# A change to a kernel

A Trainium2 kernel in Tile. Each change is traced through the code before it is run; then its result is given, and at the end why.

## The inputs

From the reference program:

~~~python
D_MODEL = 1024
BATCH = 1
SEQ = 256
DEPTH = 2
N_META = 16
N_A_LAYERS = DEPTH // 2
N_B_LAYERS = DEPTH - N_A_LAYERS
CONV_W = 3
N_HEADS = 8
QK_NOPE_DIM = 128
QK_ROPE_DIM = 64
V_DIM = 128
Q_RANK = 384
KV_RANK = 256
ROPE_THETA = 10000.0
Q_BLOCK = 128
N_GROUPS = 8
EXPERTS_PER_GROUP = 8
N_EXPERTS = N_GROUPS * EXPERTS_PER_GROUP
TOP_K_IN_GROUP = 2
D_EXPERT = 256
EXPERT_BLOCK = 128
NORM_EPS = 1e-6
MIX_WIDTH = 2 * D_MODEL
HEAD_DIM = 128
HGRN_WIDTH = MIX_WIDTH // 2
NSA_WIDTH = MIX_WIDTH - HGRN_WIDTH
HGRN_HEADS = HGRN_WIDTH // HEAD_DIM
NSA_HEADS = NSA_WIDTH // HEAD_DIM
NSA_KV_GROUPS = 2
NSA_HEADS_PER_GROUP = NSA_HEADS // NSA_KV_GROUPS
KV_WIDTH = NSA_KV_GROUPS * HEAD_DIM
N_BRANCHES = 3
HGRN_CHUNK = 64
CMP_BLOCK = 32
CMP_STRIDE = 16
SEL_BLOCK = 64
N_SELECT = 16
WINDOW = 512
ROPE_THETA_2 = 500000.0
ROT_DIM = HEAD_DIM // 4
FORCE_SCORE = 1e4
IN_COLS = sum(IN_SPLITS)
_drawn_inputs = setup_inputs
def setup_inputs(seed=0):
    out = dict(first_inputs(seed))
    for name, value in second_inputs(seed + 1).items():
        if name != "x":
            out[name + "_2"] = value
    return out
def setup_inputs(seed=0):
    import zlib
    import numpy as np
    out = dict(_drawn_inputs(seed))
    spreads = {}
    factors = {'kv_norm_g': 6.676,
     'ckv_norm_g': 6.503,
     'cq_norm_g': 8.0,
     'cmp_pos_k_2': 8.0,
     'cmp_b1_k_2': 64.0,
     'cmp_b1_v_2': 8.0}
    for name, (base, spread) in spreads.items():
        noise = np.random.default_rng([zlib.crc32(name.encode()), seed]).standard_normal(out[name].shape)
        drawn = base * np.exp(spread * noise) if base else spread * noise
        out[name] = __import__('jax').numpy.asarray(drawn.astype(out[name].dtype))
    for name, factor in factors.items():
        out[name] = (out[name] * factor).astype(out[name].dtype)
    return out
~~~

## The kernel

This version passes the check below. Parts that the changes do not touch are left out, as marked.

~~~python
from contextlib import ExitStack, contextmanager
from itertools import chain
import numpy as np
import concourse.bass as bass
import concourse.tile as tile
from concourse import mybir
from concourse.bass import ds
F32 = mybir.dt.float32
BF16 = mybir.dt.bfloat16
F32R = mybir.dt.float32r
I32 = mybir.dt.int32
U32 = mybir.dt.uint32
AF = mybir.ActivationFunctionType
ALU = mybir.AluOpType
AX = mybir.AxisListType
PSUM = bass.MemoryType.PSUM
D = 1024
KT = 8
S = 256
META = 16
T = META + S
TILES = ((0, 16), (16, 128), (144, 128))
NE = 64
FE = 256
CAP = 32
BIG = 512
MAXOV = 16
EPS = 1e-6
NEG = -1e30
WSLOT = KT * T
WBUFS = 20
LEVELS = (64, 32, 16, 8, 4, 2)
SPLITS = (("hq", 1024), ("hf", 1024), ("hi", 1024), ("hz", 1024), ("nq", 1024), ("kc", 256), ("vc", 256),
          ("ks", 256), ("vs", 256), ("kw", 256), ("vw", 256), ("ng", 24), ("nz", 1024))
OFF = {}
# ... lines 36 to 39 left out
def const_arrays():
# ... lines 41 to 48 left out
    c1["iota1"] = np.tile(np.arange(1, CAP + 1)[None], (128, 1))
    c1["emask"] = (p[:, None] // CAP == np.arange(4)[None])
    c1["pcol1"] = p[:, None] + np.ones((1, 1))
    c1["iota64"] = np.tile(np.arange(64)[None], (128, 1))
    c1["thr"] = np.tile(CAP * np.arange(1, 9)[None], (128, 1))
    ev, cv = np.meshgrid(np.arange(64), np.arange(1, 9), indexing="ij")
    c1["ovbase"] = np.tile((ev * BIG + cv * CAP).reshape(1, -1), (128, 1))
# ... lines 56 to 74 left out
    c2["cval"] = np.stack([(p >= 31), np.ones(128)], 1)
    half = 16
    inv = f(500000.0) ** (f(-2.0) * np.arange(half, dtype=f) / f(32))
    for nm, pos in (("b", np.arange(S)), ("c", np.minimum(16 * n + 31, S - 1))):
        ang = (pos.astype(f)[:, None] * inv[None, :]).astype(f)
# ... lines 80 to 100 left out
class Builder:
    def __init__(self, tc, a, out, lays, stop=None, dbg=None):
        self.tc, self.nc, self.a, self.out = tc, tc.nc, a, out
        self.lays = lays
        self.stop, self.dbg = stop, dbg
        self.ev = 0
    def wload(self, src, kt, cols):
        w = self.wp.tile([128, WSLOT], F32, name="w", tag="w")
        v = w[:, :kt * cols].rearrange("p (k c) -> p k c", k=kt)
        self.nc.sync.dma_start(out=v, in_=src.rearrange("(k p) c -> p k c", p=128))
        return v
    def wload_flat(self, src):
        w = self.wp.tile([128, WSLOT], F32, name="w", tag="w")[:, :KT * 256]
        self.nc.sync.dma_start(out=w, in_=src)
        return w
    def wload_four(self, src):
        w = self.wp.tile([128, WSLOT], F32, name="w", tag="w")[:, :KT * 256]
        self.nc.sync.dma_start(out=w.rearrange("p (e k m) -> p e k m", e=4, k=2), in_=src)
        return w
    def half(self, name, dt=F32):
        if name in self.halves:
            return self.halves.pop(name)
        w = self.wp.tile([128, WSLOT], dt, name=name, tag="w")
        self.halves[name] = w[:, 1024:2048]
        return w[:, :1024]
    def slot(self, name, n=T, dt=F32):
        w = self.wp.tile([128, WSLOT], dt, name=name, tag="w")
        return w[:, :KT * n].rearrange("p (k t) -> p k t", k=KT)
    def ahead(self, n):
        while self.plan_i < len(self.plan) and len(self.ready) < n:
            self.ready.append(self.plan[self.plan_i]())
            self.plan_i += 1
    def take(self):
        self.ahead(1)
        w = self.ready.pop(0)
        self.taken += 1
        self.ahead(self.depth)
        return w
    def make_plan(self):
        a, P = self.a, []
        kinds = self.kinds = {}
        def dense(src, c0, n, kind=self.split_w, g=None):
            k = src.shape[0] // 128
            P.append(lambda: self.wload(src[:, c0:c0 + n], k, n))
            kinds[len(P) - 1] = lambda w: kind(w, self.vec[g] if g else None)
        def moe(layer, following):
            for q in range(NE // 4):
                if q == NE // 4 - EARLY:
# ... lines 149 to 166 left out
        def first_mla():
            dense(a["w_dkv"], 0, 256, g="kv")
            dense(a["w_dq"][0], 0, 256, g="mix1")
        moe(0, first_mla)
        dense(a["w_dq"][0], 256, 128, g="mix1")
        dense(a["w_dkv"], 256, 64, self.split_rope, "kv")
        for src, i, n in (("ukv", 0, 1024), ("uq", 0, 384), ("uq", 1, 384), ("uq", 2, 384), ("ukv", 1, 1024), ("uq", 3, 384)):
            if src == "ukv":
                dense(a["w_ukv"], n * i, n, g="ckv")
            else:
                dense(a["w_uq"][0], n * i, n, self.split_heads, "cq0")
        for half in range(2):
            for g in range(2):
                dense(a["w_o"][0, 512 * half:512 * half + 512], 512 * g, 512)
        moe(1, lambda: [dense(a["w_in_2"][0], OFF["hq"] + c, 256) for c in (0, 256)])
        for l in range(2):
            for nm, c0, n in ORDER2[l == 0:]:
# ... lines 184 to 187 left out
                else:
                    for c in range(c0, c0 + n, 256):
                        dense(a["w_in_2"][l], OFF[nm] + c, 256)
            for half in range(2):
                for g in range(4):
                    s = a["w_out_2"][l, 1024 * half:1024 * half + 1024]
                    dense(s, 256 * g, 256)
        self.plan, self.plan_i, self.ready, self.halves = P, 0, [], {}
        self.taken, self.parts = 0, []
        self.depth = DEPTH['conv']
        self.nscr = (1, 6)
    def copy(self, out, in_, eng=None, scale=1.0):
        if eng is None:
            self.ev += 1
            eng = "av"[self.ev % 2]
        if eng == "a":
            f = AF.Copy if isinstance(scale, float) else AF.Identity
            self.nc.scalar.activation(out=out, in_=in_, func=f, scale=scale)
        elif isinstance(scale, float):
            self.nc.vector.tensor_copy(out, in_)
        else:
            self.nc.vector.tensor_scalar(out, in_, scale, None, op0=ALU.mult)
    def mm(self, out, lhsT, rhs, start, stop):
        self.nc.tensor.matmul(out, lhsT, rhs, start=start, stop=stop)
    def bank(self, tag="mm"):
        return self.pp.tile([128, 512], F32, name=tag, tag=tag, bufs=self.banks.get(tag))
    def banked(self, name, **tags):
        self.banks = tags
        return self.tc.tile_pool(name=name, bufs=1, space=PSUM)
    def split(self, x, hi, lo, g=None):
        nc = self.nc
        if g is None:
            nc.scalar.activation(out=hi, in_=x, func=AF.Copy)
            self.sub(lo, x, hi)
            return hi, lo
        for k in range(x.shape[1]):
            col, h = g[:, k:k + 1], hi[:, k].bitcast(F32)
            nc.scalar.activation(out=hi[:, k], in_=x[:, k], func=AF.Identity, scale=col)
            nc.vector.scalar_tensor_tensor(lo[:, k], x[:, k], col, h, op0=ALU.mult, op1=ALU.subtract)
        return hi, lo
    def sub(self, lo, x, hi):
        V, h = self.nc.vector, hi.bitcast(F32)
        if len(x.shape) == 3 and x.shape[1] * x.shape[2] >= 1024:
            m = (x.shape[1] + 1) // 2
            for k in (slice(0, m), slice(m, x.shape[1])):
                V.tensor_tensor(out=lo[:, k], in0=x[:, k], in1=h[:, k], op=ALU.subtract)
        else:
            V.tensor_tensor(out=lo, in0=x, in1=h, op=ALU.subtract)
    def presplit(self, n):
        while len(self.parts) < n and self.taken in self.kinds:
            f = self.kinds[self.taken]
            self.parts.append(f(self.take()))
    def take_split(self):
        self.presplit(2)
        return self.parts.pop(0)
    def split_w(self, w, g):
        K, n = w.shape[1], w.shape[2]
        return self.split(w, *[t[:, :K * n].rearrange("p (k c) -> p k c", k=K) for t in self.pair()], g)
    def pair(self):
        return [self.wp.tile([128, WSLOT], F32R, name="w" + x, tag="w") for x in "hl"]
    def split_heads(self, w, g):
        pair = [t[:, :3 * 384].rearrange("p (k c) -> p k c", k=3) for t in self.pair()]
        src = w.rearrange("p k (h c) -> p k h c", c=192)
        for lo, hi, o in ((0, 128, slice(0, 256)), (128, 192, slice(256, 384))):
            self.split(src[:, :, :, lo:hi], *[t[:, :, o].rearrange("p k (h c) -> p k h c", h=2) for t in pair], g)
        return pair
    def split_rope(self, w, g):
        pair = [self.half("wk", F32R).rearrange("p (k j c) -> p k j c", k=KT, j=2) for _ in range(2)]
        for k in range(KT):
            self.copy(w[:, k], w[:, k], "a", g[:, k:k + 1])
        for j in range(2):
            self.split(w, *[t[:, :, j] for t in pair])
        return [t.rearrange("p k j c -> p k (j c)") for t in pair]
    def dense(self, out, w, x, ws, xs=slice(None), start=True, stop=True):
        K = w[0].shape[1]
        for k in range(K):
            for a, (l, r) in enumerate(((w[0], x[0]), (w[0], x[1]), (w[1], x[0]))):
                self.mm(out, l[:, k, ws], r[:, k, xs], start and k == a == 0, stop and k == K - 1 and a == 2)
    def split_x(self, name, src, n, g=None, new=None):
        l, h = self.slot(name, n, F32R), self.slot(name + "h", n, F32R)
        for k in range(KT):
            x = src[:, k]
            if g is not None:
                x = new("nx", [128, n])
                self.nc.vector.tensor_scalar(x, src[:, k], g[:, k:k + 1], None, op0=ALU.mult)
            self.split(x, h[:, k], l[:, k])
        return h, l
    def sumsq(self, new, src, n, g=None):
        nc = self.nc
        acc, last = new("acc", [128, n]), []
        for k in range(KT):
            sq = acc if k == 0 else new("sq", [128, n])
            nc.scalar.activation(out=sq, in_=src[:, k], func=AF.Square, scale=1.0 if g is None else g[:, k:k + 1])
            if k >= KT - 2:
                last.append(sq)
            elif k:
                nc.vector.tensor_add(acc, acc, sq)
        return [acc] + last
    def total(self, terms, n, tag="mm"):
        ps = self.bank(tag)
        for i, t in enumerate(terms):
            self.mm(ps[:, :n], self.ones, t, i == 0, i == len(terms) - 1)
        return ps[:, :n]
    def column(self, row, tiles, pool, name):
        c = pool.tile([128, len(tiles)], F32, name=name, tag=name)
        p = self.bank()
        for i, (t0, n) in enumerate(tiles):
            self.mm(p[:n, i:i + 1], row[:, t0:t0 + n], self.ident[:, 0:1], True, True)
        for i, (t0, n) in enumerate(tiles):
            self.nc.vector.tensor_copy(c[:n, i:i + 1], p[:n, i:i + 1])
        return c
    def scratch(self, pool):
        def maker(tag, bufs):
            return lambda name, shape: pool.tile(shape, F32, name=name, tag=tag, bufs=bufs)
        return maker("big", self.nscr[0]), maker("small", self.nscr[1])
    def rsqrt(self, new, ss, dim, r=None):
        nc, V = self.nc, self.nc.vector
        sh = list(ss.shape)
        ms = new("ms", sh)
        V.tensor_scalar(ms, ss, 1.0 / dim, EPS, op0=ALU.mult, op1=ALU.add)
        r = new("rstd", sh) if r is None else r
        nc.scalar.activation(out=r, in_=ss, func=AF.Ln, scale=1.0 / dim, bias=self.eps[:sh[0]])
        nc.scalar.activation(out=r, in_=r, func=AF.Exp, scale=-0.5)
        V.tensor_mul(ms, ms, r)
        V.scalar_tensor_tensor(ms, ms, -0.5, r, op0=ALU.mult, op1=ALU.mult)
        V.scalar_tensor_tensor(r, ms, 1.5, r, op0=ALU.add, op1=ALU.mult)
        return r
    @contextmanager
    def in_order(self, *engines, after=False):
        traced = self.nc.cur_bb.bb.instructions
        n = len(traced)
        yield
        for e in engines:
            last = [i for i in traced[:n] if i.engine == e.engine][-1:] if after else []
            mine = last + [i for i in traced[n:] if i.engine == e.engine]
            for a, b in zip(mine, mine[1:]):
                self.tc.add_manual_dep(b, a.name, mybir.DependencyInfo(
                    mybir.DependencyClass.NoSync, mybir.DependencyReason.DATA), reason="in_order")
    def exp_ln(self):
        self.tc.keep_in_program_order(self.nc.scalar.preload_act_table_set("natural_log_exp_and_others"))
    def mark(self, label):
        if MARKS is not None:
            MARKS.append((int(self.nc.get_next_instruction_name().split("-")[1]), label))
    def dump(self, name, ap):
        if self.dbg and name in self.dbg:
            self.nc.sync.dma_start(out=self.dbg[name], in_=ap)
    def build(self):
        nc, tc, a = self.nc, self.tc, self.a
        with ExitStack() as st:
# ... lines 337 to 339 left out
            self.wp = st.enter_context(tc.tile_pool(name="wp", bufs=WBUFS))
            with ExitStack() as s1:
                self.start(st, s1)
                self.conv()
                self.dump("h1", self.hT)
                if self.stop == "conv":
                    return
                self.moe(0)
                self.dump("h2", self.hT)
                if self.stop == "moe0":
                    return
                self.mla()
                self.dump("h3", self.hT)
                if self.stop == "mla":
                    return
                self.moe(1)
                self.dump("h4", self.hT)
                if self.stop == "moe1":
                    return
            self.block2()
    def load_consts(self, pool, i):
        c = pool.tile([128, self.a[f"const{i}"].shape[1]], F32, name=f"const{i}")
        self.nc.sync.dma_start(out=c, in_=self.a[f"const{i}"])
        self.c.update({k: c[:, o:o + n] for k, (o, n) in self.lays[i].items()})
    def start(self, st, s1):
        nc, tc, a = self.nc, self.tc, self.a
        self.kp = kp = st.enter_context(tc.tile_pool(name="kp", bufs=1))
        self.cp = cp = s1.enter_context(tc.tile_pool(name="c1", bufs=1))
        self.c, self.vec = {}, {}
        self.mark("load")
        self.exp_ln()
        self.hT = self.slot("hT")
        with self.banked("ldp", mm=4) as self.pp:
            xs = []
            for i, (t0, n) in enumerate(TILES):
                x = self.half("x")
                nc.sync.dma_start(out=x[:n], in_=a["meta_tokens"] if i == 0 else a["x"][0, t0 - META:t0 - META + n])
                xs.append(x[:n])
# ... lines 378 to 380 left out
            self.eps = kp.tile([128, 1], F32, name="eps")
            nc.vector.memset(self.eps, EPS)
            self.three = kp.tile([128, 1], F32, name="three")
            nc.vector.memset(self.three, 1.5)
            self.load_vectors(0, (
                ("mix", a["norm_mix_g"]), ("ffn", a["norm_ffn_g"]), ("conv", a["conv_w"][0, :, 0, :]),
                ("kv", a["kv_norm_g"]), ("fin", a["final_norm_g"]), ("ckv", a["ckv_norm_g"]), ("cq", a["cq_norm_g"])))
            self.ahead(self.depth)
# ... lines 389 to 393 left out
    def load_vectors(self, i, table):
        nc = self.nc
        raw = self.cp.tile([128, 128], F32, name="raw", tag="raw")
        cols = self.kp.tile([128, 128], F32, name=f"vec{i}")
        o = 0
        for name, v in table:
            L = v.shape[0] if len(v.shape) == 2 else 1
# ... lines 401 to 409 left out
    def start_more(self):
# ... lines 411 to 415 left out
        for l in range(2):
            self.gpk.append(cp.tile([128, KT], F32, name=f"gpk{l}"))
            nc.sync.dma_start(out=self.gpk[l], in_=a["norm_ffn_g"][l].rearrange("(p k) -> p k", k=KT))
        self.gg = self.kp.tile([128, KT], F32, name="gg")
# ... lines 420 to 422 left out
        self.ones16 = cp.tile([128, 128], BF16, name="ones16")
        nc.gpsimd.tensor_copy(self.ones16, self.ones)
        self.before16 = cp.tile([128, 128], BF16, name="before16")
        nc.gpsimd.tensor_copy(self.before16, self.c["before"])
    def only2(self, hT):
        nc, tc = self.nc, self.tc
        with ExitStack() as st:
            self.make_plan()
            self.wp = st.enter_context(tc.tile_pool(name="wp", bufs=WBUFS))
# ... lines 432 to 440 left out
    def add_h(self, k, ps, t0=0):
        self.nc.vector.tensor_add(self.hT[:, k, t0:], self.hT[:, k, t0:], ps)
    def conv(self):
        nc, tc, a = self.nc, self.tc, self.a
        V = nc.vector
        self.mark("conv")
        with tc.tile_pool(name="cv", bufs=1) as cp, self.banked("cvp", mm=5, lg=1, tp=2) as self.pp:
            new = self.scratch(cp)[1]
            hn = self.split_x("hn", self.hT, T, self.vec["mix0"], new)
            self.presplit(2)
            cw = [self.vec[f"conv{s}"] for s in range(3)]
            r, r2 = [cp.tile([128, T], F32, name=nm) for nm in ("r", "r2")]
            yh, yl = self.slot("yh", T, F32R), self.slot("yl", T, F32R)
            for g in range(4):
                if g == 1:
                    self.start_more()
                cs = cp.tile([128, 2, T], F32, name="cs", bufs=2)
                z = cp.tile([128, 2, T + 2], F32, name="z", bufs=2)
# ... lines 459 to 490 left out
    def router(self, layer, new, lgt, tpt):
        nc, V, a = self.nc, self.nc.vector, self.a
        self.layer = layer
        self.tiles = TILES[layer:]
# ... lines 495 to 497 left out
        rt = self.cp.tile([128, KT, 72], F32, name="rt", tag="rt")
        nc.scalar.dma_start(out=rt[:, :, 0:8], in_=a["w_grp"][layer].rearrange("(k p) e -> p k e", p=128))
        nc.scalar.dma_start(out=rt[:, :, 8:72], in_=a["w_exp"][layer].rearrange("(k p) e -> p k e", p=128))
        with self.in_order(V, after=True):
            V.tensor_tensor(out=rt, in0=rt, in1=g[:, :, None].to_broadcast([128, KT, 72]), op=ALU.mult)
        self.hp = [[self.half("hp0" if n < 128 else "hp", F32R).rearrange("t (k p) -> t k p", k=KT) for _ in "hl"]
                   for _, n in self.tiles]
        if b0 == 0:
# ... lines 506 to 525 left out
        lgs = self.cp.tile([72, T], F32, name="lgs", tag="lgs")[:, :nT]
        self.copy(lgs, lg[:72, :nT], "a")
        pl = self.bank(tpt)
        self.L = self.cp.tile([128, 3, 72], F32, name="L", tag="L")
# ... lines 530 to 534 left out
        self.ssum = self.cp.tile([128, 3], F32, name="ssum", tag="ssum")
# ... lines 536 to 544 left out
    def by_tile(self, out, p, n):
        nt, first = len(self.tiles), int(self.b0 == 0)
        if first:
            self.nc.vector.tensor_copy(out[:META, 0], p[:META, 0:n])
        self.nc.vector.tensor_copy(out[:, first:nt], p[:, n * first:n * nt].rearrange("p (i c) -> p i c", c=n))
    def token_major(self, quarter, tag="mm"):
        nc, rest = self.nc, []
        for i, (t0, n) in enumerate(self.tiles):
            p = self.bank(tag)
            for q in range(2):
                nc.tensor.transpose(p[:n, 128 * q:128 * q + 128], self.hT[:, 2 * quarter + q, t0:t0 + n], self.ident)
            hi, lo = [t[:n, :, 32 * quarter:32 * quarter + 32].rearrange("t k p -> t p k") for t in self.hp[i]]
            x = p[:n, :256].rearrange("t (p k) -> t p k", k=8)
            nc.scalar.activation(out=hi, in_=x, func=AF.Copy)
            rest.append(lambda lo=lo, x=x, hi=hi: nc.vector.tensor_tensor(out=lo, in0=x, in1=hi.bitcast(F32), op=ALU.subtract))
        return rest
    def route(self, mp, rp):
        nc, c = self.nc, self.c
        V = nc.vector
        def tl(name, shape, dt=F32):
            p = mp if name in ("cm", "code", "counts", "wt", "g5") else rp
            return p.tile(shape, dt, name=name, tag=name)
        with self.in_order(nc.tensor):
            with self.in_order(V):
                chosen = self.choose(mp, tl)
        return chosen[-1], lambda: self.weigh(tl, *chosen[:-1])
    def keep_busy(self, n):
        p = self.bank("idle")
        for i in range(n):
            self.nc.tensor.transpose(p[:, 128 * (i % 4):128 * (i % 4) + 128], self.ident, self.ident)
    def choose(self, mp, tl):
        nc, c = self.nc, self.c
        V = nc.vector
        tiles, b0, nt, nT = self.tiles, self.b0, len(self.tiles), self.nT
        first = int(tiles[0][1] < 128)
        L = self.L[:, :nt]
# ... lines 581 to 589 left out
        V.tensor_copy(gf, gi[:, :, 0:1])
        oh = tl("oh", [128, nt, 8])
        i64 = c["iota64"]
        V.tensor_tensor(out=oh, in0=i64[:, None, 0:8].to_broadcast([128, nt, 8]),
                        in1=gf.to_broadcast([128, nt, 8]), op=ALU.is_equal)
        tmp = tl("tmp8", [128, nt, 8, 8])
        V.tensor_tensor(out=tmp, in0=L[:, :, 8:72].rearrange("p i (g e) -> p i e g", g=8),
                        in1=oh[:, :, None, :].to_broadcast([128, nt, 8, 8]), op=ALU.mult)
        ein = tl("ein", [128, nt, 8])
        V.tensor_reduce(out=ein, in_=tmp, axis=AX.X, op=ALU.add)
# ... lines 600 to 627 left out
    def weigh(self, tl, oh2, asg, cm, L, gm, em):
        nc, c = self.nc, self.c
        V = nc.vector
        tiles, nt, i64 = self.tiles, len(self.tiles), c["iota64"]
# ... lines 632 to 670 left out
    def select(self, mp, j):
        nt = len(self.tiles)
        sel = mp.tile([128, nt, 8 * CAP], F32R, name="sel", bufs=2)
        sh = [128, nt, 8, CAP]
        self.nc.vector.tensor_tensor(out=sel.rearrange("p i (e c) -> p i e c", e=8),
                                     in0=self.cm[:, :, 8 * j:8 * j + 8, None].to_broadcast(sh),
                                     in1=self.c["iota1"][:, None, None, :].to_broadcast(sh), op=ALU.is_equal)
        return sel
    def overflow(self, mp, counts):
        nc, c = self.nc, self.c
        V = nc.vector
        big = self.slot("ovl", 256).rearrange("p k t -> p (k t)")
        fl, rk, scr = [big[:, 512 * i:512 * i + 512] for i in range(3)]
        fl = fl.rearrange("p (e c) -> p e c", e=NE)
# ... lines 685 to 689 left out
        cnt = mp.tile([1, 1], I32, name="cnt")
        V.tensor_copy(cnt, rk[0:1, NE * 8 - 1:NE * 8])
        V.scalar_tensor_tensor(fl2, rk, c["pcol1"], fl2, op0=ALU.is_equal, op1=ALU.mult)
        ov = mp.tile([128, 2], F32, name="ov")
# ... lines 694 to 702 left out
        ovb = mp.tile([128, MAXOV], F32, name="ovb")
        V.tensor_copy(ovb, p[:, :MAXOV])
        ove = mp.tile([1, MAXOV], I32, name="ove")
        V.tensor_copy(ove, p[0:1, MAXOV:2 * MAXOV])
        return cnt, ovb, ove
    def gather(self, sel, nE, tag="pa", eng=None):
        M = CAP * nE
        xg = self.slot("xg", M)
        kb = 2 if nE > 1 else KT
        for k0 in range(0, KT, kb):
            self.gather2(xg, k0, kb, sel, M, tag, eng)
        return xg
    def gather2(self, xg, k0, kb, sel, M, tag, eng):
        p = self.bank(tag)
        for k in range(k0, k0 + kb):
            pairs = [(i, a) for i in range(len(self.tiles)) for a in range(2)]
            for i, a in pairs:
                self.mm(p[:, M * (k - k0):M * (k - k0) + M], self.hp[i][a][:, k], sel[:, i],
                        (i, a) == pairs[0], (i, a) == pairs[-1])
        for k in range(k0, k0 + kb):
            self.copy(xg[:, k], p[:, M * (k - k0):M * (k - k0) + M], eng, self.gpk[self.layer][:, k:k + 1])
    def enter(self, sel, take):
        xg, ws, pg = self.slot("xg", 8 * CAP), take(), self.bank("pg")
        for i in range(KT // 2 + 1):
            if i < KT // 2:
                self.gather2(xg, 2 * i, 2, sel, 8 * CAP, "pa", "a")
            for k in range(2):
                for e in range(4 if i else 0):
                    r = CAP * e
                    self.mm(pg[r:r + CAP, :256], xg[:, 2 * i - 2 + k, r:r + CAP], ws[i - 1][:, 512 * e + 256 * k:512 * e + 256 * k + 256],
                            i == 1 and k == 0, i == KT // 2 and k == 1)
        return xg, pg
    def gate_up(self, mp, xg, o, rcol, take, nE, pg=None):
        nc = self.nc
        M = CAP * nE
        first = int(pg is not None)
        pg = pg if first else self.bank("pg")
        for j in range(first, 2):
            ws = take()
            for k in range(KT):
                for e in range(nE):
                    r = CAP * e
                    self.mm(pg[r:r + CAP, 256 * j:256 * j + 256], xg[:, k, o + r:o + r + CAP], ws[e][:, 256 * k:256 * k + 256],
                            k == 0, k == KT - 1)
        sg = mp.tile([128, 256], F32, name="sg", tag="sg", bufs=2)
        nc.scalar.activation(out=sg[:M], in_=pg[:M, :256], func=AF.Silu, scale=rcol[:M])
        nc.vector.tensor_tensor(out=sg[:M], in0=sg[:M], in1=pg[:M, 256:], op=ALU.mult)
        return sg
    def down(self, mp, sg, selT, gcol, take, nE, by_expert=False):
        nc = self.nc
        M = CAP * nE
        pt = self.bank("pt")
        for c in range(2):
            nc.tensor.transpose(pt[:, M * c:M * c + M], sg[:M, 128 * c:128 * c + 128], self.ident[:M, :M])
        st = mp.tile([128, 2, 128], F32, name="st", tag="st", bufs=2)
        self.copy(st[:, :, :M], pt[:, :2 * M].rearrange("p (c m) -> p c m", c=2), "v")
        pd = [self.bank("pd") for _ in range(2)]
        ws = take()
        order = [(h, c, e) for h in range(2) for c in range(2) for e in range(nE)]
        if by_expert:
            order.sort(key=lambda x: x[2])
        for h, c, e in order:
            self.mm(pd[h][CAP * e:CAP * e + CAP], st[:, c, CAP * e:CAP * e + CAP], ws[e][:, c, 512 * h:512 * h + 512],
                    c == 0, c == 1)
        if nE > 1:
            oh, ol = [self.half("o", F32R) for _ in "hl"]
        else:
            oh, ol = [self.slot("o1" + x, 128, F32R).rearrange("p k c -> p (k c)") for x in "hl"]
        for h in range(2):
            d = slice(512 * h, 512 * h + 512)
            nc.scalar.activation(out=oh[:M, d], in_=pd[h][:M], func=AF.Identity, scale=gcol[:M])
            nc.vector.scalar_tensor_tensor(ol[:M, d], pd[h][:M], gcol[:M], oh[:M, d].bitcast(F32), op0=ALU.mult, op1=ALU.subtract)
        for k in range(KT):
            p = self.bank("pc")
            for a, o in enumerate((oh, ol)):
                self.mm(p[:, :self.nT], o[:M, 128 * k:128 * k + 128], selT, a == 0, a == 1)
            self.add_h(k, p[:, :self.nT], self.b0)
    def moe(self, layer):
        self.mark(f"route{layer}")
        self.depth = DEPTH["moe"] + layer
        self.ahead(self.depth)
        nc, tc, c = self.nc, self.tc, self.c
        V = nc.vector
        with tc.tile_pool(name="mo", bufs=1) as mp:
            NQ = NE // 4
            four = lambda: [self.take() for _ in range(4)]
            with ExitStack() as st:
                with tc.tile_pool(name="rt", bufs=1) as rp:
                    with self.banked("mop", mm=6, idle=1) as self.pp:
                        sel, weigh = self.route(mp, rp)
                    self.mark(f"experts{layer}")
                    self.pp = st.enter_context(self.banked("moq", pa=2, pg=1, pt=1, pd=2, pc=2))
                    self.depth = DEPTH["experts"]
                    with self.in_order(nc.tensor, after=True):
                        xg, pg = self.enter(sel, four)
                    with self.in_order(V, after=True):
                        code, counts = weigh()
                mq = st.enter_context(tc.tile_pool(name="me", bufs=1))
                with self.in_order(nc.scalar, V, after=True):
                    to = self.slots4(mq, sel, 0)
                for q in range(NQ):
                    last = q == NQ - 1
                    if last:
                        self.depth = DEPTH["over"]
                    with self.in_order(nc.scalar, V, after=True):
                        if q % 2 and not last:
                            sel = self.select(mp, (q + 1) // 2)
                        if not last:
                            nto = self.slots4(mq, sel, q + 1)
                        sg = self.gate_up(mq, xg, 128 * (q % 2), to[2], four, 4, None if q else pg)
                        if last:
                            self.exp_ln()
                        if q % 2 and not last:
                            xg = self.gather(sel, 8)
                        self.down(mq, sg, *to[:2], four, 4, last)
                        to = nto
                    if q == NQ - EARLY - 1:
                        self.presplit(2)
                    if q == 1:
                        over = self.overflow(mq, counts)
                    if q == NQ // 2 - 2:
                        self.depth = DEPTH["mid"]
                    if q == NQ // 2 - 1:
                        self.mark(f"over{layer}")
                        self.overflown(mq, layer, code, over)
                        self.depth = DEPTH["experts"]
                        self.mark(f"experts{layer}b")
    def to_slots(self, mp, sel, m, weigh, cols):
        nc, n = self.nc, self.nT
        p = self.bank("pt")
        for i, (t0, nt) in enumerate(self.tiles):
            o = t0 - self.b0
            nc.tensor.transpose(p[:m, o:o + nt], sel[:nt, i].bitcast(F32), self.ident[:nt, :nt])
        weigh(p[:m, T:T + cols])
        s = mp.tile([128, n], F32R, name="selT", bufs=2)
        self.copy(s[:m], p[:m, :n], "a")
        return s[:m], p[:m, T:T + cols]
    def slots4(self, mp, sel, q):
        V = self.nc.vector
        sel = sel[:, :, 128 * (q % 2):128 * (q % 2) + 128]
        def weigh(out):
            for i, (t0, n) in enumerate(self.tiles):
                self.mm(out, sel[:n, i].bitcast(F32), self.g5[:n, i, q], i == 0, i == len(self.tiles) - 1)
        s, w = self.to_slots(mp, sel, 128, weigh, 5)
        g = mp.tile([128, 6], F32, name="gcol", bufs=3)
        V.scalar_tensor_tensor(g[:, 2:6], w[:, 0:4], 1.0, self.c["emask"], op0=ALU.mult, op1=ALU.mult, accum_out=g[:, 0:1])
        V.tensor_copy(g[:, 1:2], w[:, 4:5])
        return s, g[:, 0:1], g[:, 1:2]
    def overflown(self, mp, layer, code, over):
        nc, tc, c = self.nc, self.tc, self.c
        V = nc.vector
        cnt, ovb, ove = over
        nt = len(self.tiles)
        n = nc.values_load(cnt[0:1, 0:1], min_val=0, max_val=MAXOV)
        with tc.For_i(0, n, 1) as it:
            e = nc.sync.value_load(ove[0:1, ds(it, 1)], min_val=0, max_val=NE - 1)
            base = mp.tile([128, 1], F32, name="base")
            V.tensor_copy(base, ovb[:, ds(it, 1)])
            sel = mp.tile([128, nt, CAP], F32R, name="selo")
            V.tensor_tensor(out=sel, in0=self.cm[:, :, 0:CAP], in1=self.cm[:, :, 0:CAP], op=ALU.not_equal)
            parts = [mp.tile([128, nt, CAP], F32, name=f"selo{j}") for j in (1, 2)]
# ... lines 864 to 872 left out
            def weigh(out):
                for i, (t0, m) in enumerate(self.tiles):
                    for j, s in enumerate(parts):
                        self.mm(out[:, 0:1], s[:m, i], self.wt[:m, i, j:j + 1], i == j == 0, i == nt - 1 and j == 1)
                for i, (t0, m) in enumerate(self.tiles):
                    self.mm(out[:, 1:2], sel[:m, i].bitcast(F32), self.wt[:m, i, 2:3], i == 0, i == nt - 1)
            selT, w = self.to_slots(mp, sel, CAP, weigh, 2)
            g = mp.tile([128, 2], F32, name="gcolo")
# ... lines 881 to 883 left out
    def mla(self):
        nc, tc, c = self.nc, self.tc, self.c
        V = nc.vector
        self.mark("mla")
        self.depth = DEPTH["mla"]
        self.nscr = (1, 6)
        with tc.tile_pool(name="ml", bufs=1) as mp, self.banked("mlp", mm=2, A=3, T=2, O=1) as self.pp:
# ... lines 891 to 895 left out
            row = lambda nm: mp.tile([128, T], F32, name=nm)
            r, r2 = row("r"), row("r2")
            c128 = lambda m: slice(128 * m, 128 * m + 128)
            def latent(name, hl, K, cols, t0=0):
                h, l = hl[:, 0], hl[:, 1]
                n = T - t0
                terms, m = [], 0
# ... lines 903 to 919 left out
                return (h, l), f
            two = lambda name, K, n=T: self.slot(name, n, F32R)[:, :2 * K].rearrange("p (i k) t -> p i k t", i=2)
            ckv, rk = latent("ckv", two("ckv", 2), 2, (2,))
            cq, rq = latent("cq", two("cq", 3, S), 3, (2, 1), META)
# ... lines 924 to 926 left out
            kr = mp.tile([128, 1, T], F32, name="kr")
            V.tensor_mul(kr[:, 0], p[:, :T], r)
            self.rope_a(mp, kr, 1, 0)
            rkc = self.column(rk, TILES, mp, "rkc")
            kn = self.slot("kn")
            v = [mp.tile([16, D], F32, name="v0")] + [self.half("v") for _ in range(2)]
            qn = self.slot("qn", S)
            qr = mp.tile([128, 4, S], F32, name="qr")
            oT = self.slot("oT", S, F32R)
            oh = self.slot("oh", S, F32R)
            self.mark("mla_attn")
            def ukv(g):
# ... lines 939 to 952 left out
            def uq(g):
                w = self.take_split()
                for j in range(3):
                    p = self.bank()
                    self.dense(p[:, :S], w, cq, c128(j))
                    V.tensor_mul(qn[:, 2 * g + j] if j < 2 else qr[:, g], p[:, :S], rq)
                    yield
                self.rope_a(mp, qr[:, g:g + 1], 1, META)
                yield
            def wo(half):
                for c in range(2):
                    w = self.take_split()
                    for j in range(4):
                        p = self.bank()
                        self.dense(p[:, :S], w, [t[:, 4 * half:4 * half + 4] for t in (oh, oT)], c128(j))
                        self.add_h(4 * c + j, p[:, :S], META)
                        yield
            def scores(h):
                ro = 64 * (h % 2)
                ps = [self.bank("A"), self.bank("A")]
                out = []
                for i, (t0, n) in enumerate(TILES[1:]):
                    ke = t0 + n
                    p = ps[i][:, :ke]
                    self.mm(p, qn[:, h, t0 - META:t0 - META + n], kn[:, h, :ke], True, False)
                    self.mm(p, qr[ro:ro + 64, h // 2, t0 - META:t0 - META + n], kr[ro:ro + 64, 0, :ke], False, True)
                    out.append(self.softmax(mp, p, c["mask"][:n, 144 - t0:144 - t0 + ke], sc, n, ke))
                return out
            def attend(h, prs):
                ptA, ptB = self.bank("T"), self.bank("T")
                for i, (t0, n) in enumerate(TILES[1:]):
                    pr, sm = prs[i]
                    rc = mp.tile([128, 1], F32, name="rc", bufs=4)
# ... lines 986 to 993 left out
                sB = mp.tile([128, 384], F32, name="sB", bufs=2)
# ... lines 995 to 997 left out
            def pv(h, sA, sB):
                po = self.bank("O")
                hs = slice(128 * h, 128 * h + 128)
                self.mm(po[:, :S], v[0][:, hs], sA, True, False)
                self.mm(po[:, :S], v[1][:, hs], sB[:, :256], False, False)
                self.mm(po[:, 128:S], v[2][:, hs], sB[:, 256:], False, True)
                nc.scalar.activation(out=oh[:, h], in_=po[:, :S], func=AF.Copy)
                V.tensor_tensor(out=oT[:, h], in0=po[:, :S], in1=oh[:, h].bitcast(F32), op=ALU.subtract)
            for g in (ukv(0), uq(0)):
                for _ in g:
# ... lines 1008 to 1034 left out
    def softmax(self, mp, s, mask, sc, n, m):
        nc = self.nc
        small = self.scratch(mp)[1]
        t = small("sm_t", [128, T])
        mx = mp.tile([128, 1], F32, name="sm_m", tag="sm_m", bufs=6)
        nc.vector.tensor_tensor_reduce(out=t[:n, :m], in0=s, in1=mask, scale=-sc, scalar=3e38, op0=ALU.add,
                                       op1=ALU.min, accum_out=mx[:n])
        pr = small("sm_p", [128, T])
        sm = mp.tile([128, 1], F32, name="sm_s", tag="sm_s", bufs=6)
        nc.scalar.activation(out=pr[:n, :m], in_=t[:n, :m], func=AF.Exp, scale=-1.0, bias=mx[:n], accum_out=sm[:n])
        return pr[:n, :m], sm[:n]
    def rope_a(self, mp, x, n, t0):
        V, c = self.nc.vector, self.c
        m = T - t0
        for i in range(n):
            p = self.bank()
            self.mm(p[:, :m], c["perm"], x[:, i], True, True)
            t = self.scratch(mp)[1]("ropet", [128, m])
            V.tensor_mul(t, p[:, :m], c["sina"][:, t0:])
            V.tensor_mul(x[:, i], x[:, i], c["cosa"][:, t0:])
            V.tensor_add(x[:, i], x[:, i], t)
    def act_tile(self, name):
        return self.slot(name, S)
    def scaled(self, out, p, r):
        self.nc.vector.tensor_tensor(out=out, in0=p, in1=r[:, None, :].to_broadcast(list(p.shape)), op=ALU.mult)
    def proj_f(self, n, fn, tag="mm"):
        for c in range(0, n, 256):
            w = self.take_split()
            p = self.bank(tag)
            for j in range(2):
                self.dense(p[:, S * j:S * j + S], w, self.xn, slice(128 * j, 128 * j + 128))
            fn(c // 128, p.rearrange("p (j t) -> p j t", j=2))
            yield
    def proj_t(self, n, fn):
        for c in range(0, n, 256):
            w = self.take_split()
            p = self.bank()
            for b in range(2):
                self.dense(p[:, 256 * b:256 * b + 256], self.xn, w, slice(128 * b, 128 * b + 128))
            fn(c, p.rearrange("p (b c) -> p b c", b=2))
            yield
    def block2(self):
        nc, tc, a = self.nc, self.tc, self.a
        with ExitStack() as st:
            cp = self.bp = st.enter_context(tc.tile_pool(name="c2", bufs=1))
            self.load_consts(cp, 2)
            self.nscr = (2, 6)
            for l in range(2):
                self.layer2(l)
    def lower_bounds(self, cp):
        nc, V = self.nc, self.nc.vector
        t = lambda n: cp.tile([128, KT], F32, name=n)
# ... lines 1087 to 1110 left out
    def layer2(self, l):
        nc, tc, a, c = self.nc, self.tc, self.a, self.c
        V = nc.vector
        self.depth = DEPTH["b2"]
        with tc.tile_pool(name="b2", bufs=1) as mp, self.banked("b2p", mm=2, A=3, T=2, O=1) as self.pp:
            tl = lambda n, sh, **k: mp.tile(sh, F32, name=n, tag=n, **k)
# ... lines 1117 to 1136 left out
            else:
                x2 = self.x2
                xg, yg, yf, r = self.parted
                with self.in_order(nc.scalar):
                    self.presplit(1)
                    xl, xh = self.slot("xn", S, F32R), self.slot("xnh", S, F32R)
                    for k in range(KT):
                        V.tensor_mul(yg[:, k], yg[:, k], r)
# ... lines 1145 to 1190 left out
            def run(*gens):
                for g in gens:
                    for _ in g:
                        pass
            def weave(main, fill, n=1):
                for _ in main:
                    for _ in range(n):
                        next(fill, None)
            def by_tokens(out, p):
                for b in range(2):
                    self.copy(out[:, b], p[:, b], None, rc[:, b:b + 1])
            pf = lambda o: self.proj_f(512, lambda m, p: forget(m + o, p))
            pq = lambda o: self.proj_f(512, lambda m, p: self.scaled(q[:, m + o:m + o + 2], p, R))
            hi = self.act_tile("hi").rearrange("p k t -> p (k t)").rearrange("p (b c) -> p b c", b=2)
            oh = self.act_tile("oh")
            first = self.proj_f(512, lambda m, p: self.copy(q[:, m:m + 2], p))
            next(first)
# ... lines 1208 to 1216 left out
            fill = chain(pf(4), pq(4), self.proj_t(1024, lambda o, p: by_tokens(hi[:, :, o:o + 256], p)))
            weave(self.hgrn(mp, 0, lf, kk, q, hi, oh, gout), fill)
            run(fill)
            if l == 0:
# ... lines 1221 to 1224 left out
            kcat = tl("kcat", [128, 2, 528])
            kv4 = self.slot("kv4", 256)
            vs, vw, *kc = [kv4[:, 2 * i:2 * i + 2] for i in range(4)]
            vcmp = tl("vcmp", [16, 2, 128])
# ... lines 1229 to 1233 left out
            def turned(out, p):
                t = big("ropeb", [32, 2, S])
                V.stream_shuffle(out=t, in_=p[:32], mask=[(i + 16) % 32 for i in range(32)])
                self.scaled(out, p, rcos)
                V.tensor_tensor(out=t, in0=t, in1=bc(rsin, S), op=ALU.mult)
                V.tensor_add(out[:32], out[:32], t)
# ... lines 1240 to 1255 left out
            def gates():
                with self.in_order(nc.scalar, V, after=True):
                    w = self.split(wng, *[mp.tile([128, KT, 24], F32R, name="wng" + x) for x in "hl"])
# ... lines 1259 to 1279 left out
            def mixed():
                for s in (d, g, d, ck, g, d, ck, d, g, ck, cv, d, ck, cv, d, cv, d, cv):
                    next(s, None)
                    if s is d:
                        yield
            fill = mixed()
            weave(self.hgrn(mp, 1, lf, kk, q, hi, oh, gout), fill)
            run(fill)
            self.mark(f"cmp{l}")
# ... lines 1289 to 1293 left out
            def gate_h():
                zsh, zsl = self.slot("zsh", S, F32R), self.slot("zsl", S, F32R)
                for z in (zh, zn):
                    nc.scalar.activation(out=z, in_=z, func=AF.Silu)
                self.exp_ln()
                for k in range(KT):
                    V.tensor_mul(zh[:, k], zh[:, k], oh[:, k])
                    self.split(zh[:, k], zsh[:, k], zsl[:, k])
                yield from out_half((zsh, zsl), lambda g, p: self.copy(y[g], p))
            def out_half(z, fn):
                for g in range(4):
                    w = self.take_split()
                    p = self.bank()
                    for j in range(2):
                        self.dense(p[:, 256 * j:256 * j + 256], *((z, w) if l else (w, z)), slice(128 * j, 128 * j + 128))
                    fn(g, p.rearrange("p (j t) -> p j t", j=2))
                    yield
# ... lines 1311 to 1315 left out
            self.mark(f"out{l}")
            znh, znl = self.slot("znh", S, F32R), self.slot("znl", S, F32R)
            for k in range(KT):
                V.tensor_mul(zn[:, k], zn[:, k], on[:, k])
                self.split(zn[:, k], znh[:, k], znl[:, k])
            if l == 0:
# ... lines 1322 to 1327 left out
                def add(g, p):
                    V.tensor_add(y[g], y[g], p)
                    for k in (2 * g, 2 * g + 1):
                        nc.scalar.activation(out=yg[:, k], in_=yf[:, k], func=AF.Identity, scale=gy[:, k:k + 1])
                run(out_half((znh, znl), add))
                r = self.rsqrt(small, self.total(self.sumsq(small, yf, S), S), D, self.bp.tile([128, S], F32, name="rpost"))
                self.parted = xg, yg, yf, r
                return
            grow = self.half("grow")
            for h in range(2):
                p = self.bank("A")
# ... lines 1339 to 1350 left out
            def add(g, p):
                V.tensor_add(y[g], y[g], p)
                for b in range(2):
                    nc.scalar.activation(out=small("sq", [128, S]), in_=y[g][:, b], func=AF.Square, accum_out=ss[:, b, g:g + 1])
                V.tensor_tensor(out=y[g], in0=y[g], in1=grow[:, None, 256 * g:256 * g + 256].to_broadcast([128, 2, 256]),
                                        op=ALU.mult)
# ... lines 1357 to 1365 left out
    def rope_b(self, mp, x, cos, sin, n, m):
        V = self.nc.vector
        t = self.scratch(mp)[0]("ropeb", [32, n, m])
        V.stream_shuffle(out=t, in_=x, mask=[(i + 16) % 32 for i in range(32)])
        V.tensor_tensor(out=t, in0=t, in1=sin, op=ALU.mult)
        V.tensor_tensor(out=x, in0=x, in1=cos, op=ALU.mult)
        V.tensor_add(x, x, t)
    def compress(self, mp, kv, cw):
# ... lines 1374 to 1377 left out
        posT = mp.tile([128, 32], F32, name="posT", tag="posT", bufs=2)
        self.copy(posT, p[:, :32])
        F = self.half("F").rearrange("p (l g n) -> p l g n", l=32, g=2)
# ... lines 1381 to 1394 left out
        part = mp.tile([128, 128], F32, name="cpart", tag="cpart", bufs=2)
# ... lines 1396 to 1398 left out
        nb = mp.tile([128, 1], F32, name="nb1", tag="nb1", bufs=2)
        V.tensor_scalar(nb, b1, -1.0, None, op0=ALU.mult)
        e = mp.tile([128, 32], F32, name="ce", tag="ce", bufs=2)
# ... lines 1402 to 1407 left out
    def hgrn(self, mp, g, lf, kk, q, hi, z, gout):
        nc, V, c = self.nc, self.nc.vector, self.c
        tl = lambda n, sh, **k: mp.tile(sh, F32, name=n, tag=n, **k)
# ... lines 1411 to 1415 left out
        AT = self.wp.tile([128, WSLOT], F32, name="AT", tag="w")[:, :1536].rearrange("p (i h t) -> p i h t", i=3, h=4)
        blocks = lambda x: [x[:, :, 128:256], x[:, :, 0:128]]
        fl = lambda x: x.rearrange("p h t -> p (h t)")
        K0, K1 = [self.half("qk").rearrange("p (h t) -> p h t", h=4) for _ in range(2)]
        nc.scalar.activation(out=fl(K0), in_=fl(kg), func=AF.Exp, scale=-1.0)
        V.tensor_tensor(out=fl(kg), in0=fl(kg), in1=b, op=ALU.add)
# ... lines 1422 to 1432 left out
        def scale(L):
            E = self.half("qk")
# ... lines 1435 to 1495 left out
    def nsa(self, mp, nq, kcat, vcmp, vs, vw, ga, on):
        nc, V, c = self.nc, self.nc.vector, self.c
        tl = lambda n, sh, **k: mp.tile(sh, F32, name=n, tag=n, **k)
        big, small = self.scratch(mp)
        sc = 128 ** -0.5
        def scores(h):
            g, out = h // 4, []
            sm, mx = tl("nsm", [128, 2, 3], bufs=2), tl("nmx", [128, 2, 3], bufs=2)
            for b in range(2):
# ... lines 1505 to 1511 left out
                P = []
# ... lines 1513 to 1517 left out
                    nc.scalar.activation(out=t, in_=t, func=AF.Exp, scale=-1.0, bias=mx[:, b, br:br + 1],
                                         accum_out=sm[:, b, br:br + 1])
                    P.append(t)
                out.append(P)
            V.tensor_scalar(sm, sm, 1e-30, None, op0=ALU.max)
            V.reciprocal(out=sm, in_=sm)
            V.tensor_mul(sm, sm, ga[:, :, 3 * h:3 * h + 3])
            for b in range(2):
                for br in range(3):
                    self.copy(out[b][br], out[b][br], "v" if br == 2 else "a", sm[:, b, br:br + 1])
            return out
        def attend(h, Ps):
            g = h // 4
            pS, pW = self.bank("T"), self.bank("T")
            for b, P in enumerate(Ps):
                nc.tensor.transpose((pS, pW)[b][:16, 384:512], P[0], self.ident)
                for br, pt in ((1, pS), (2, pW)):
                    for j in range(b + 1):
                        nc.tensor.transpose(pt[:, 128 * b + 128 * j:128 * b + 128 * j + 128],
                                            P[br][:, 128 * j:128 * j + 128], self.ident)
            tc_, tS, tW = small("ntc", [16, S]), big("ntS", [128, 384]), big("ntW", [128, 384])
            self.copy(tS, pS[:, :384], "a")
            self.copy(tW, pW[:, :384], "a")
            for b, pt in enumerate((pS, pW)):
                self.copy(tc_[:, 128 * b:128 * b + 128], pt[:16, 384:512], "a")
            return tc_, tS, tW
        def pv(h, tc_, tS, tW):
            g = h // 4
            po = self.bank("O")
            vg = slice(128 * g, 128 * g + 128)
            self.mm(po[:, :S], vcmp[:, g], tc_, True, False)
            for v, t, last in ((vs, tS, False), (vw, tW, True)):
                self.mm(po[:, :S], v[:, 0, vg], t[:, :S], False, False)
                self.mm(po[:, 128:S], v[:, 1, vg], t[:, S:], False, last)
            self.copy(on[:, h], po[:, :S])
        pr = scores(0)
        yield
        for h in range(8):
            nxt = scores(h + 1) if h < 7 else None
            yield
            t = attend(h, pr)
            yield
            pv(h, *t)
            pr = nxt
ORDER2 = (("hq", 0, 512), ("hf", 0, 512), ("hf", 512, 512), ("hq", 512, 512), ("hi", 0, 1024), ("kc", 0, 256), ("vc", 0, 256),
          ("ks", 0, 256), ("cmpk", 0, 0), ("kw", 0, 256), ("vs", 0, 256), ("cmpv", 0, 0), ("vw", 0, 256),
          ("nq", 0, 1024), ("hz", 0, 1024), ("nz", 0, 1024))
EARLY = 2
DEPTH = {"conv": 5, "over": 7, "moe": 14, "experts": 8, "mid": 8, "mla": 3, "b2": 2}
MANUAL = False
MARKS = None
INS = ['x', 'meta_tokens', 'norm_mix_g', 'norm_ffn_g', 'conv_w_in', 'conv_w', 'conv_w_out', 'kv_norm_g', 'w_dkv',
       'ckv_norm_g', 'w_ukv', 'w_dq', 'cq_norm_g', 'w_uq', 'w_o', 'w_grp', 'w_exp', 'w_gate', 'w_up', 'w_down',
       'final_norm_g', 'pre_norm_2', 'post_norm_2', 'w_in_2', 'hgrn_lb_logits_2', 'hgrn_out_norm_2',
       'cmp_pos_k_2', 'cmp_w1_k_2', 'cmp_b1_k_2', 'cmp_w2_k_2', 'cmp_pos_v_2', 'cmp_w1_v_2', 'cmp_b1_v_2',
       'cmp_w2_v_2', 'w_out_2']
def kernel(**inputs):
    import concourse.bacc as _bacc
    import concourse.tile as _tile
    from concourse.bass_utils import run_bass_kernel_spmd as _run
    tables = const_arrays()
    host = {n: np.ascontiguousarray(inputs[n]) for n in INS}
    host.update({f"const{i}": t for i, (t, _) in enumerate(tables)})
    nc = _bacc.Bacc("TRN2", target_bir_lowering=False, num_devices=1)
    arrays, aps = {}, {}
    for n, v in host.items():
        arrays[f"in_{n}_dram"] = v
        aps[n] = nc.dram_tensor(f"in_{n}_dram", v.shape, mybir.dt.from_np(v.dtype), kind="ExternalInput").ap()
    out = nc.dram_tensor("out_0_dram", (S, D), F32, kind="ExternalOutput").ap()
    with _tile.TileContext(nc) as tc:
        Builder(tc, aps, out, [lay for _, lay in tables]).build()
    r = _run(nc, [arrays], core_ids=[0])
    return np.asarray(r.results[0]["out_0_dram"]).reshape(1, S, D)
~~~

## The check

Each version is built for the chip and then run in the instruction-level simulator with its race detector on. The run must end, and the outputs must be finite and agree with the reference within bounds. A version can fail by a data race, a semaphore race, a deadlock, NaN or inf, wrong values, a read of memory that it has not written, or a refusal by the build. The simulator fills memory that was never written with NaN and refuses most reads of bytes that still belong to an earlier tile. Tile gives a tile its slot at its first write; tiles of one tag take their slots in the order in which the code first writes them, while other ready work may be reordered; a deadlock over slots is found when the kernel is built. The race detector takes semaphore waits and drains, with what follows from them, as order. Queue order serves between TensorE's matmuls and transposes, except in the row-tile case below; on another engine it does not order a compute instruction's write after an earlier compute instruction's read, whatever the distance. It also counts as data races, when nothing orders them, two engines on one PSUM bank and 32-partition quadrant, reads included; two matmuls from different row tiles of one tiling mode into one bank and quadrant; and two Pool instructions in which different Q7 cores both read or both write the same 16 partitions, the cores being counted from each operand's start partition. A wait on an engine's compute instruction covers its earlier compute instructions. Most reads of SBUF or PSUM bytes last written under another tensor's name are refused, padding included.

## Change 1, to the kernel above

~~~diff
--- before.py
+++ after.py
@@ -1563,7 +1563,7 @@
           ("ks", 0, 256), ("cmpk", 0, 0), ("kw", 0, 256), ("vs", 0, 256), ("cmpv", 0, 0), ("vw", 0, 256),
           ("nq", 0, 1024), ("hz", 0, 1024), ("nz", 0, 1024))
 EARLY = 2
-DEPTH = {"conv": 5, "over": 7, "moe": 14, "experts": 8, "mid": 8, "mla": 3, "b2": 2}
+DEPTH = {"conv": 5, "over": 7, "moe": 14, "experts": 8, "mid": 10, "mla": 3, "b2": 2}
 MANUAL = False
 MARKS = None
 INS = ['x', 'meta_tokens', 'norm_mix_g', 'norm_ffn_g', 'conv_w_in', 'conv_w', 'conv_w_out', 'kv_norm_g', 'w_dkv',
~~~

### Trace

1. The single hunk changes `DEPTH["mid"]` from 8 to 10. It touches `self.depth` inside `moe`, the prefetch in `ahead`/`take`, and the slots of tag "w" in pool `wp` (`WBUFS = 20`, each tile `[128, WSLOT]`, F32 or F32R). No PSUM bank, shape, index or instruction form changes.

2. Where the value is read. `if q == NQ // 2 - 2: self.depth = DEPTH["mid"]` runs at the end of q = 6 (NQ = 16). `if q == NQ // 2 - 1:` runs `self.overflown(...)` at the end of q = 7 and then `self.depth = DEPTH["experts"]` (8). The new depth therefore acts on the takes of q = 7 and on any `take` inside `overflown`, in both layers.

3. SBUF space. The pool is 20 × 2176 × 4 B = 174,080 B per partition whatever the depth. Only the number of simultaneously live tiles changes, so a refusal for space cannot come from this hunk.

4. The takes, by hand. `take` pops one entry, then calls `self.ahead(self.depth)`. For q ≥ 1, `gate_up` calls `four` twice and `down` once, giving 12 takes per trip.
 - Trips q = 1 to q = 6: `ready` holds 8 after each take.
 - q = 7, first take: the pop leaves 7 and the refill issues 3 loads to reach 10. The other 11 takes issue one load each.
 - q = 8: depth is 8. Take 1 leaves 9 and take 2 leaves 8, neither loading. From take 3 the issue matches the passing version.
 - q = 15: `self.depth = DEPTH["over"]`, unaffected.
 The plan order and `self.taken` are unchanged, so each matmul receives the same weights. The arithmetic is the same, and no path to wrong values or NaN opens.

5. Question: does the slot count overflow within q = 7? Tiles get slots in write order. At the fourth take of a `four`, the tiles in hand are 4 current weights plus 10 ready.
 - First `four` of `gate_up`: `hT` 1, current `xg` 1, `self.hp` halves, weights 14. For layer 0, `half("hp0")` twice gives 1 slot and `half("hp")` four times gives 2 slots, so 3. Total 19. In layer 1 `tiles = TILES[1:]` gives 2 slots, total 18.
 - In `down`: `xg = self.gather(sel, 8)` has written the new `xg`. The old one's last readers are the `gate_up` matmuls, traced earlier, so it can be released. `hT` 1, hp 3, `xg` 1, weights 14 make 19. Then `self.half("o", F32R)` twice takes one slot, first written after the `pd` matmuls. Total at most 20.
 - `big = self.slot("ovl", 256)` from q = 1 yields `cnt`, `ovb` and `ove` in `mq`, and its printed readers lie in `overflow`, so it is not counted as live.
 The straight-line peak is 20 of 20, which fits with nothing spare. Any other long-lived "w" tile in omitted lines would still leave the four down weights to free a slot for "o", since their readers precede its write.

6. Question: what is live across `with tc.For_i(0, n, 1)` in `overflown`? The loop body is scheduled apart, so tiles written before it and read after it hold their slots throughout: `hT` 1, hp 3, `xg` for q = 8 and 9 1, ready weights 10. That is 15 in layer 0 and 14 in layer 1, against 13 and 12 before the change. Five slots remain for the body in layer 0, down from seven.

7. What the body needs. The end of `overflown` and the `moe` part of `make_plan` are left out. The printed `nE == 1` branches give the demand of one overflow expert:
 - `gather`: `self.slot("xg", M)`, 1 slot.
 - `gate_up`: two `take()` calls, 2 weight tiles.
 - `down`: one `take()`, 1 weight tile.
 - `self.slot("o1" + x, 128, F32R)` for "h" and "l", 2 slots.
 That is 6 tiles against 5 free slots. Does that force a cycle? The sixth, "o1l", is first written after the `pd` matmuls. By then `xg` and the gate and up weights have had their last reads in `gate_up`, and none of those reads depends on "o1l". With release inside the body the live peak is about 4: `xg` plus three weights if all are loaded early. The fifth slot serves "o1h", and a freed one serves "o1l". The printed lines show no circular wait.

8. Queue neighbours. The two extra loads issue on `nc.sync` before the loop, ahead of `nc.sync.value_load(ove...)`. Their slots are freed by readers traced in q = 7, none of which waits on the loop. `in_order(nc.scalar, V, after=True)` does not chain the sync queue. Tile's release dependency orders each DMA write after the previous tile's readers, which closes the race and stale-read suspicion.

9. Weighing. Space, values and ordering close in steps 3, 4 and 8. The only fault in reach is a slot deadlock at build in layer 0's overflow loop, where the margin falls from 7 to 5 slots against 6 tiles. It requires either no reuse inside the body or a further live tile in omitted lines, and neither is shown. The riskiest access is the first write of "o1l". It is closed by `gate_up`'s matmul reading `xg[:, k, o + r:o + r + CAP]` and `ws[e]` last, before `down`. The forecast is a narrow pass, with deadlock as the alternative.

Verdict before the run: it passes the check (chance of passing: 57 in 100).

### Result

The version deadlocked.

~~~text
DeadlockException: Deadlock detected!
Tile xg_3318 (needed by I-3265, BassTileLoopBlock from kernel.py::857) is waiting for a slot of tag 'w' of pool 'wp' (bufs=20); only 15 of that tag's slots are held (by hT_65, hp0_1089, hp_1090, hp_1091, w_3043, w_3045, w_3079, w_3081, w_3083, w_3085, w_3190, w_3192, w_3194, w_3196, xg_3122), but this control-flow block can't start until as many are free as its body uses.
If the tiles on a line above must be live at the same time, raise bufs= for their tag or give some of them another tag.
  line 1587, in kernel: with _tile.TileContext(nc) as tc:
~~~

## Trying a fix

The message counts 15 of the 20 "w" slots held before the loop block: `hT`, three `hp` tiles, `xg_3122` and ten `w` tiles. Those are step 6's numbers for layer 0, and five slots are free. The block needs as many free slots at entry as its body newly takes, so step 7's reuse argument does not admit it with five. The body's likely tiles are `xg`, three weights and two "o1" tiles, six in all. With "mid" at 8 thirteen were held and seven free, which sufficed. `"mid": 10` keeps ten unread weights over the block, and their readers come after it. A repair can bring `ready` back to 8 before `overflown`. Lowering `self.depth` before `down` in q = 7 does so while `gate_up` still prefetches to 10; a larger `WBUFS` would need space not shown.

~~~diff
--- before.py
+++ after.py
@@ -815,4 +815,6 @@
                         if q % 2 and not last:
                             xg = self.gather(sel, 8)
+                        if q == NQ // 2 - 1:
+                            self.depth = DEPTH["experts"]
                         self.down(mq, sg, *to[:2], four, 4, last)
                         to = nto
~~~

In q = 7 the eight takes of `gate_up` leave ten tiles ready. The four takes of `down` leave 9, 8, 8 and 8, so the loop again meets thirteen held slots and seven free in layer 0, twelve and eight in layer 1. From there the plan position equals the passing version's. The run already scheduled the deeper loads up to the loop. What remains is a changed order of ready work around `down`, a small risk. Chance of passing: 93 in 100.

The patched version passed the check.

The run confirms that eight ready tiles at the loop let the build finish; the patched version was not run on a chip. It cures the fault. `"mid": 10` still acts through the eight takes of `gate_up`, and the prefetch of two more weights across the overflow loop is given up. The six body tiles rest partly on left-out lines: the two builds show only a demand of six or seven slots. The sentence that a repair must bring `ready` back to 8 is therefore stricter than what is shown: nine ready tiles would leave six slots free, which would do if the body uses six.

## Why change 1 failed

The deciding rule comes from the message: a control-flow block cannot start until as many slots of the tag are free as its body uses beyond the tiles already held. Five free slots did not meet that demand, although step 7 put the live peak at about four. It is likely that reuse inside the body does not lower what is asked at entry, but part of the body is left out, so its exact count is not shown. Tiles written before the loop whose last reads are scheduled after it cannot be released to meet that demand. Depth 8 protected the passing kernel, with two fewer weights ready when `overflown` began.

On a chip. The build stops while the instructions are being ordered, so no program exists and nothing reaches a chip.

The trace in hindsight. Step 7 went wrong. Step 6 had counted the held and free slots as the message does, and step 7 counted "6 tiles against 5 free slots". It then closed the suspicion with "With release inside the body the live peak is about 4", assuming without a check that the loop may start with fewer free slots than its body newly takes. No printed line supports that. Step 6 had itself noted that the body is scheduled apart, so the shortfall of one should have stood and led the forecast. Step 9 named the right alternative, a slot deadlock in layer 0's overflow loop, but closed it on `gate_up`'s last reads before "o1l"; the message names `xg`, at entry to the block. Steps 3 and 4 hold: the pool's size does not depend on the depth, and the takes are counted rightly.

To carry over. When a change keeps more tiles live across a control-flow block, such as a `tc.For_i`, whose body takes tiles of the same tag, add the tiles held across the loop to the slots that the body newly takes and compare the sum with `bufs`. Here 15 held and a likely 6 in the body exceeded 20, and release inside the body did not let the block start.
